# A change to a kernel

A Trainium2 kernel in raw Bass. Each change is traced through the code before it is run; then its result is given, and at the end why.

## The inputs

From the reference program:

~~~python
D_MODEL = 1024
BATCH = 1
SEQ = 256
DEPTH = 2
N_EVEN = (DEPTH + 1) // 2
N_ODD = DEPTH // 2
MLA_HEADS = 8
MLA_Q_RANK = 384
MLA_KV_RANK = 256
MLA_NOPE = 64
MLA_ROPE = 32
MLA_V = 64
MLA_QK = MLA_NOPE + MLA_ROPE
Q_BLOCK = 128
RET_HEADS = 8
RET_DK = 64
RET_DV = 64
RET_CHUNK = 128
RET_DECAY_BASE = 5.0
GLA_HEADS = 4
GLA_DK = 128
GLA_DV = 256
GLA_GATE_RANK = 16
GLA_TAU = 16.0
GLA_CHUNK = 64
D_FF = 2816
CONV_W = 3
ROPE_THETA = 10000.0
EPS = 1e-6
EVEN_SPLIT = (MLA_Q_RANK, MLA_KV_RANK, MLA_ROPE,
              RET_HEADS * RET_DK, RET_HEADS * RET_DK, RET_HEADS * RET_DV, RET_HEADS * RET_DV)
EVEN_IN = MLA_Q_RANK + MLA_KV_RANK + MLA_ROPE + 2 * RET_HEADS * RET_DK + 2 * RET_HEADS * RET_DV
EVEN_OUT = MLA_HEADS * MLA_V + RET_HEADS * RET_DV
ODD_SPLIT = (GLA_HEADS * GLA_DK, GLA_HEADS * GLA_DK, GLA_HEADS * GLA_DV, GLA_HEADS * GLA_DV,
             GLA_GATE_RANK, GLA_GATE_RANK)
ODD_OUT = GLA_HEADS * GLA_DV
GRID_W = 64
CTX_LEN = 256
ATT_HEADS = 8
def setup_inputs(seed=0):
    out = dict(first_inputs(seed))
    for name, value in second_inputs(seed + 1).items():
        if name != "x":
            out[name + "_2"] = value
    return out
def setup_inputs(seed=0):
    import zlib
    import numpy as np
    out = dict(_drawn_inputs(seed))
    spreads = {}
    factors = {'mla_q_norm': 8.0,
     'mla_kv_norm': 8.0,
     'mla_q_head_norm': 8.0,
     'mla_k_head_norm': 8.0,
     'ret_out_norm': 4.107,
     'gla_b_gate_fwd': 3.365,
     'gla_b_gate_bwd': 3.527,
     'gla_out_norm': 3.943,
     'ffn_conv_b': 3.226,
     'norm1_g_2': 7.67,
     'norm2_g_2': 5.42,
     'conv_b_2': 64.0,
     'attn_sink_2': 8.0,
     'g_att_2': 8.0,
     'g_ml_2': 8.0,
     'b_router_2': 6.631,
     'final_g_2': 7.998}
    for name, (base, spread) in spreads.items():
        noise = np.random.default_rng([zlib.crc32(name.encode()), seed]).standard_normal(out[name].shape)
        drawn = base * np.exp(spread * noise) if base else spread * noise
        out[name] = jnp.asarray(drawn.astype(out[name].dtype))
    for name, factor in factors.items():
        out[name] = (out[name] * factor).astype(out[name].dtype)
    return out
~~~

## The kernel

This version passes the check below. Parts that the changes do not touch are left out, as marked.

~~~python
from collections import namedtuple
from contextlib import ExitStack
import numpy as np
import concourse.bass as bass
from concourse import mybir
from concourse.alu_op_type import AluOpType as ALU
ACT = mybir.ActivationFunctionType
AX = mybir.AxisListType
F32 = mybir.dt.float32
I32 = mybir.dt.int32
F32R = mybir.dt.float32r
P = 128
T = 256
TT = T // P
D = 1024
KD = D // P
F = 2816
KF = F // P
EPS = 1e-6
HUGE = 1e30
MH, MQK, MNOPE, MROPE, MV = 8, 96, 64, 32, 64
# ... lines 22 to 24 left out
RH, RD = 8, 64
GH, GK, GV, GC, GR, TAU = 4, 128, 256, 64, 16, 16.0
AH, AG, AD = 8, 2, 64
LH, LK, LV = 4, 64, 128
CAP = 15.0
NE = 8
# ... lines 31 to 35 left out
COLS = {}
NCOLS = 0
# ... lines 38 to 41 left out
    COLS[_name] = NCOLS
# ... lines 43 to 59 left out
NM = 256
# ... lines 61 to 65 left out
    tiles = [weights[p.name][p.at][p.row0:p.row1, p.col0:p.col1].reshape(-1, P, p.col1 - p.col0) for p in parts]
    return np.stack(tiles, 2).transpose(1, 0, 2, 3).reshape(-1)
def expert_pieces(x):
    up = [[Piece(w, (0, x), r * 512, (r + 1) * 512, j * NM, (j + 1) * NM) for w in ("exp_w1_2", "exp_w3_2")]
          for j in range(NP) for r in range(2)]
# ... lines 71 to 74 left out
MOD_PIECES = 48
# ... lines 76 to 81 stand in the diff
    p = np.arange(P)
# ... lines 83 to 122 left out
        self.engine, self.sig, self.order, self.steps, self.told = engine, sig, sig(name), 0, {}
    def step(self, ins):
        ins.then_inc(self.order, 1)
        self.steps += 1
        self.engine.wait_ge(self.order, self.steps)
    def tell(self, ins, name):
        ins.then_inc(self.sig(name), 1)
        self.told[name] = self.told.get(name, 0) + 1
        self.engine.wait_ge(self.sig(name), self.told[name])
    def wait(self, name, n):
        self.engine.wait_ge(self.sig(name), n)
def build(nc, A, out):
    ctx = ExitStack()
    with ctx:
        def sb(name, shape, dt=F32):
            return ctx.enter_context(nc.sbuf_tensor(name, shape, dt))
        sems = {}
        def sig(name):
            if name not in sems:
                sems[name] = ctx.enter_context(nc.semaphore(name))
            return sems[name]
# ... lines 144 to 148 left out
        res = sb("res", [P, 2, KD, T])
        h, h_lo = sb_twice("h", [P, 2, KD, T])
        extra = sb("extra", [P, 2 * KD * T], F32R)
        areaA, areaA_r = sb_twice("areaA", [P, 11280])
        areaB, areaB_r = sb_twice("areaB", [P, 8192])
        temp = sb("temp", [P, 1024])
        cst = sb("cst", [P, NKEEP])
        cols = sb("cols", [P, NCOLS])
        rows = sb("rows", [P, NROWS])
        mods = sb("mods", [P, 2, 48, 2])
        stat = sb("stat", [P, 96])
        passes = sb("passes", [P, 2], I32)
        ps = ctx.enter_context(nc.psum_tensor("ps", [P, 8, 512], F32))
        def keep(name, n):
            return cst[:, CST[name]:CST[name] + n]
# ... lines 164 to 169 stand in the diff
        def area(t, at, *dims):
# ... lines 171 to 224 left out
        g1 = [area(areaA_r, i * KF * T, KF, T) for i in range(2)]
        g2 = area(areaA, 0, KF, 2 * T)
        g2r = [area(areaB_r, 2048 + 4096 * i, 4, 2 * T) for i in range(2)]
# ... lines 228 to 237 left out
        sel8, before, slots, slot = (moe_const[:, a:b] for a, b in ((0, NE * P), (NE * P, NE * P + P),
                                                                    (NE * P + P, NE * P + 2 * P),
                                                                    (NE * P + 2 * P, NE * P + 2 * P + 2)))
# ... lines 241 to 259 left out
        first_split = {}
        block = ctx.enter_context(nc.Block())
        STILES = {0: [2, 3, 0, 1], 1: [2, 3]}
# ... lines 263 to 275 left out
        def _(pe):
            def take(*key, bank=None):
                if bank is None:
                    bank = turn[0] % turn[1]
                    turn[0] += 1
                u = Use(bank, bank_uses[bank])
                bank_uses[bank] += 1
                assert key not in uses, key
                uses[key] = u
                if u.nth:
                    pe.wait_ge(bank_free[bank], u.nth)
                return u
            def full(ins, u):
                ins.then_inc(bank_full[u.bank], 1)
# ... lines 290 to 313 left out
            def mm(o, l, r, start=True, stop=True):
                return pe.matmul(o, l, r, start=start, stop=stop, skip_group_check=True)
            def mm3(o, left, right, start, stop):
# ... lines 317 to 332 stand in the diff
                h_tiles[:] = [h_tiles[1], h_tiles[1] + n * KD]
            def wait_h(hf, k):
                pe.wait_ge(sig("h_lo"), h_tiles[0] + hf * KD + k + 1)
            def project(tag, w, c0, c1, tiles, first=False):
                for j, a in enumerate(range(c0, c1, 512)):
                    b = min(a + 512, c1)
                    us = []
                    for half in range(2):
                        v = split_chunk(Piece(*w, half * 512, (half + 1) * 512, a, b), "p (k c) -> p k c", k=4)
                        for x, t in enumerate(tiles):
                            if half == 0:
                                us.append(take(tag, j, t))
                            for k in range(4):
                                kk = 4 * half + k
                                if first and j == 0:
                                    wait_h(t // 2, kk)
# ... lines 349 to 351 left out
                            if half == 1:
                                full(m, us[x])
# ... lines 354 to 360 stand in the diff
                    for m2 in range(2):
                        u = take(tag, 2 * c + m2)
                        for k in range(KD):
                            if c == 0 and m2 == 0 and k in (0, 4):
                                pe.wait_ge(sig("mixT_ready"), n - (k == 0))
                            m = mm3(ps[:, u.bank, 0:halves * T], lambda s: v[s][:, k, m2 * P:(m2 + 1) * P],
                                    lambda s: hs[s][:, 0:2, k, :] if halves > 1 else hs[s][:, 0, k, :],
# ... lines 368 to 373 stand in the diff
                    for g in range(2):
                        u = take(tag, "mixT", t, g)
                        for j in range(4):
# ... lines 377 to 383 stand in the diff
                    src = [Piece(*w, 0, D, c0 + m0 * P, c0 + (m0 + 1) * P) for w, c0 in (wa, wb)]
# ... lines 385 to 396 stand in the diff
                        for a in range(2):
# ... lines 398 to 406 left out
                if halves == 2:
# ... lines 408 to 429 stand in the diff
                hidden[0] += KF
# ... lines 431 to 470 left out
            def turn_mod(i):
                pe.wait_ge(sig("mod_row"), i + 1)
                u = take("modT", i, bank=6)
                for m2 in range(2):
                    m = mm(ps[:, u.bank, 2 * m2:2 * m2 + 2], modrow[:, i % 2, m2 * P:(m2 + 1) * P], keep("modsel", 2))
                full(m, u)
            filled = [0]
            def fill(n):
                for i in range(filled[0], filled[0] + n):
                    l, c = divmod(i, MOD_PIECES // 2)
                    v = chunk(Piece("w_mod_2", l, 0, D, c * 256, (c + 1) * 256), SLOT, "p (k c) -> p k c", k=8)
                    u = take("mod", i, bank=7)
                    for half in range(2):
                        for strip in range(4):
                            k = 2 * strip + half
                            m = mm(ps[32 * strip:32 * strip + 32, u.bank, 0:256], cond32[:, k, :], v[:, k, :],
                                   half == 0, half == 1)
                    full(m, u)
                    release_with(u)
                    if i:
                        turn_mod(i - 1)
# ... lines 492 to 498 stand in the diff
            fill(FILL["latents"])
# ... lines 500 to 548 left out
            for x in range(RH + 1):
# ... lines 550 to 556 left out
                if x >= 1:
# ... lines 558 to 567 left out
                    if y < RH - 1:
# ... lines 569 to 583 stand in the diff
# ... lines 584 to 614 left out
            for x in range(GH):
# ... lines 616 to 660 left out
# ... lines 661 to 672 stand in the diff
# ... lines 673 to 778 left out
# ... lines 779 to 790 stand in the diff
                us.append(u)
# ... lines 792 to 876 left out
            with pe.Fori(0, n_passes * (NE // 2)) as i:
                for e in range(2):
# ... lines 879 to 906 left out
                    for c in range(KF // 2):
                        v = expert_weights(i, e * CPE + KF + c, "p (k c) -> p k c", k=2)
                        for kk in range(2):
# ... lines 910 to 912 left out
                            for a in range(2):
                                m = mm3(ps[:, 2 + a, :], lambda s: hid[s][:, kt, :],
                                        lambda s: v[s][:, kk, a * 512:(a + 1) * 512], kt == 0, kt == KF - 1)
# ... lines 916 to 922 stand in the diff
            sp.dma_start(cols[:, :], A["cols"]).then_inc(sig("const_loaded"), 16)
            sp.dma_start(rows[:, :], A["rows"].partition_broadcast(P)).then_inc(sig("const_loaded"), 16)
            sp.dma_start(res[:, 0, :, :], A["xT"]).then_inc(sig("x_loaded"), 16)
            at = 0
            for n, (src, view, _, _) in enumerate(chunks):
                if n >= SLOTS:
                    sp.wait_ge(*chunks[n - SLOTS][2])
                end = at + P * size_of(src)
                sp.dma_start(view, A["stream"][at:end].rearrange("(p n) -> p n", p=P)).then_inc(slot_full[n % SLOTS], 16)
                at = end
            def load_expert(pair, n):
                e, c = divmod(n, CPE)
                slot = moe["plan"][n][0]
                sp.dma_start(ring[:, slot, :], A["experts"][pair * 2 + e, c, :, :]).then_inc(slot_full[slot], 16)
            for n in range(SLOTS):
                sp.wait_ge(*chunks[moe["chunk"] + n - SLOTS][2])
                load_expert(0, n)
            sp.wait_ge(sig("passes"), 1)
            last = sp.value_load(passes[0:1, 1:2], min_val=NE // 2 - 1, max_val=NE - 1)
            with sp.Fori(0, last) as i:
                for n in range(SLOTS, 2 * CPE + SLOTS):
                    sem, value, per = moe["plan"][n - SLOTS][2]
                    sp.wait_ge(sem, i * per + value)
                    sp.sem_inc(sig("slot_open"), 1)
                    load_expert((i + n // (2 * CPE)) % (NE // 2), n % (2 * CPE))
            for n in range(SLOTS, 2 * CPE):
                sem, value, per = moe["plan"][n - SLOTS][2]
# ... lines 950 to 955 stand in the diff
# ... lines 956 to 966 left out
            pool.dma_start(areaA[:, 5440:6464], C[:, CST["relp"]:CST["relp"] + 1024]).then_inc(sig("rel_loaded"), 16)
            pool.wait_ge(sig("residual"), 1)
# ... lines 969 to 976 left out
                pool.tensor_tensor(lo, src, hi.bitcast(F32), ALU.subtract).then_inc(sig("hidden_ready"), 1)
# ... lines 978 to 1003 left out
            pool.wait_ge(sig("residual"), 7)
# ... lines 1005 to 1007 left out
            with pool.Fori(0, n_passes * (NE // 2)) as i:
                for e in range(2):
                    for j in range(NP):
# ... lines 1011 to 1015 left out
# ... lines 1016 to 1024 stand in the diff
            return u
        def free(lane, ins, u, name=None):
            ins.then_inc(bank_free[u.bank], 1)
            lane.engine.wait_ge(bank_free[u.bank], u.nth + 1)
            if name:
                lane.engine.sem_inc(sig(name), 1)
# ... lines 1031 to 1054 left out
        def _(act):
# ... lines 1056 to 1069 stand in the diff
                    L.wait("att_m", ITEMS[at.tag] + n + 1)
# ... lines 1071 to 1090 left out
            def hi_upto(n):
                while his[0] < n:
                    weights_hi(his[0])
                    his[0] += 1
# ... lines 1095 to 1110 left out
            def turned_mod(i):
                l, c = divmod(i, MOD_PIECES // 2)
                u = look(act, "modT", i)
                free(L, copy(mods[:, l, 2 * c:2 * c + 2, :], ps[:, u.bank, 0:4].rearrange("p (a b) -> p a b", a=2)), u)
            def fill(n):
                for i in range(filled[0], filled[0] + n):
                    u = look(act, "mod", i)
                    free(L, copy(modrow[:, i % 2, :], ps[:, u.bank, 0:256]), u, "mod_row")
                    if i:
                        turned_mod(i - 1)
                filled[0] += n
# ... lines 1122 to 1130 left out
            L.tell(act.activation(cos, ang, ACT.Sin, scale=0.5), "sin_ready")
# ... lines 1132 to 1138 stand in the diff
            for t in range(TT):
                for i, (a, n) in enumerate(((0, CQ), (CQ, CKV))):
# ... lines 1141 to 1148 stand in the diff
                L.step(act.activation(r, r, ACT.Silu))
            act.sem_inc(sig("rg_ready"), 1)
# ... lines 1151 to 1155 left out
            for half in range(2):
                for t in range(TT):
                    u = look(act, "mla_kv", t, half)
# ... lines 1159 to 1168 stand in the diff
                    u = look(act, "mla", "qT", t, g)
# ... lines 1170 to 1177 left out
                                 ps[:, u.bank, :].rearrange("p (a b) -> p a b", a=4)), u, "ret_T")
# ... lines 1179 to 1210 stand in the diff
            for t in range(TT):
# ... lines 1212 to 1234 left out
            act.sem_inc(sig("gr_ready"), 1)
            for n in range(2 * GH):
                u = look(act, "gla_b", n)
                if n:
                    L.wait("gla_states", n)
# ... lines 1240 to 1259 stand in the diff
                    evacuate(L, copy, hi_upto, j + 2 * i, j + 11, tag, a, b, tiles, 0, dst, "proj_act")
# ... lines 1261 to 1291 left out
                for n, (sq, x, d) in enumerate(lsteps(l)):
# ... lines 1293 to 1297 left out
                    for i in range(ns - 2):
                        L.step(act.activation(lw[n % 2][:, i, :], ps[:, u.bank, 0:T], ACT.Exp,
# ... lines 1300 to 1318 stand in the diff
                        if m >= 2:
# ... lines 1320 to 1352 left out
            with act.Fori(0, n_passes * (NE // 2)) as i:
                expert_hi(i, 0)
                expert_hi(i, 1)
                for e in range(2):
                    for c in range(CPE):
# ... lines 1358 to 1369 left out
                        act.wait_ge(sig("moe_val"), i * (2 * NP) + (n + 1))
# ... lines 1371 to 1377 stand in the diff
            S, TTN, TS, STT = L.step, dve.tensor_tensor, dve.tensor_scalar, dve.scalar_tensor_tensor
            def copy(dst, src):
                return dve.tensor_copy(dst, src)
            def bc(v, axis, shape):
                return v.unsqueeze(axis).broadcast_to(shape)
# ... lines 1383 to 1404 stand in the diff
# ... lines 1405 to 1518 left out
            j = first_split["even_in"]
# ... lines 1520 to 1526 stand in the diff
                    ins = TS(v, v, stat[:, 2 * i + t:2 * i + t + 1], None, ALU.mult)
# ... lines 1528 to 1531 left out
            for t in range(TT):
# ... lines 1533 to 1541 left out
                dve.sem_inc(sig("mla_cT"), 1)
# ... lines 1543 to 1548 left out
            for i, v in enumerate(both):
                S(TTN(sq, v, v, ALU.mult))
# ... lines 1551 to 1557 stand in the diff
                S(TTN(v, v, bc(rows[:, ROWS[g]:ROWS[g] + MQK], 1, [P, 16, MQK]), ALU.mult))
# ... lines 1559 to 1562 left out
                dve.sem_inc(sig("mla_heads"), 1)
# ... lines 1564 to 1593 left out
            for t in range(TT):
# ... lines 1595 to 1597 left out
# ... lines 1598 to 1604 stand in the diff
# ... lines 1605 to 1609 left out
            def add_out(tag):
# ... lines 1611 to 1623 stand in the diff
                    if m >= 2:
                        L.wait("hidden_ready", KF * l + m - 1)
# ... lines 1626 to 1640 left out
# ... lines 1641 to 1647 stand in the diff
# ... lines 1648 to 1670 left out
            for x in range(GH):
                for d in range(2):
# ... lines 1673 to 1688 left out
                    dve.sem_inc(sig("gla_states"), 1)
# ... lines 1690 to 1699 left out
            for t in range(TT):
                v = po[:, t, 0:1024]
# ... lines 1702 to 1708 stand in the diff
# ... lines 1709 to 1712 left out
# ... lines 1713 to 1727 stand in the diff
# ... lines 1728 to 1861 left out
                for t in tiles:
                    for half, dst, nh in ((1, stat[:, 4 * t:4 * t + 4], 4), (0, stat[:, 16 + t:17 + t], 1)):
                        v = mix2[:, t, 512 * half:512 * half + 512]
# ... lines 1865 to 1871 stand in the diff
# ... lines 1872 to 1877 left out
                mixT(f"mix{l}", tiles, lambda f: col("g_att", 4 * l + f) if f < 4 else col("g_ml", 4 * l + f - 4))
                nh = 2 - l
                for m in range(KD):
                    lo_upto(first_split[f"out{l}"] + min(m // 2 + 3, 4))
                    u = look(dve, f"out{l}", m)
                    for hf in range(nh):
# ... lines 1884 to 1886 left out
                        if hf < nh - 1:
# ... lines 1888 to 1893 stand in the diff
                norm(nh, lambda hf, k: gated(l, 4, hf, k), lambda hf, k: gated(l, 3, hf, k), split=l == 0)
                if l == 0:
# ... lines 1896 to 1904 left out
                    for hf in range(2):
                        for q in range(4):
                            u = look(dve, "ffn2", "down", hf, q)
                            for i in range(2):
# ... lines 1909 to 1912 left out
# ... lines 1913 to 1919 stand in the diff
# ... lines 1920 to 2014 left out
            for q in range(4):
                u = look(dve, "moe_acc", q)
                for i in range(2):
# ... lines 2018 to 2021 left out
# ... lines 2022 to 2028 stand in the diff
# ... lines 2029 to 2070 left out
~~~

## The check

Each version is built for the chip and then run in the instruction-level simulator with its race detector on. The run must end, and the outputs must be finite and agree with the reference within bounds. A version can fail by a data race, a semaphore race, a deadlock, NaN or inf, wrong values, a read of memory that it has not written, or a refusal by the build. The simulator fills memory that was never written with NaN and refuses most reads of bytes that still belong to an earlier tile. The race detector takes semaphore waits and drains, with what follows from them, as order. Queue order serves between TensorE's matmuls and transposes, except in the row-tile case below; on another engine it does not order a compute instruction's write after an earlier compute instruction's read, whatever the distance. It also counts as data races, when nothing orders them, two engines on one PSUM bank and 32-partition quadrant, reads included; two matmuls from different row tiles of one tiling mode into one bank and quadrant; and two Pool instructions in which different Q7 cores both read or both write the same 16 partitions, the cores being counted from each operand's start partition. A wait on an engine's compute instruction covers its earlier compute instructions. Most reads of SBUF or PSUM bytes last written under another tensor's name are refused, padding included.

## Change 1, to the kernel above

~~~diff
--- before.py
+++ after.py
@@ -76,6 +76,10 @@
 FILL = {"start": 3, "latents": 2, "heads": 7, "attention": 16, "ret_rope": 3, "even_mix": 2, "ffn0": 1, "odd": 1,
         "gla_gates": 2, "gla": 8, "odd_mix": 2, "ffn1": 1}
 assert sum(FILL.values()) == MOD_PIECES
+ONE = [(0, q) for q in range(4)]
+NORM = {"even": ONE, "ffn0": ONE, "odd": ONE, "ffn1": ONE, "n1_0": [(1, q) for q in range(4)] + ONE,
+        "n2_0": [(hf, q) for q in range(4) for hf in range(2)], "n1_1": ONE + [(1, q) for q in range(4)],
+        "n2_1": ONE, "final": ONE}
 MIXED = {"even": 0, "odd": 2, "mix0": 4, "mix1": 8}
 def constants():
     c = np.zeros((P, NCST), np.float32)
@@ -164,6 +168,8 @@
         def col(name, i):
             return cols[:, COLS[name] + i:COLS[name] + i + 1]
         ident, ones = keep("ident", P), keep("ones", P)
+        rstds = areaA[:, 10368:10880]
+        warm = sb("warm", [P, 1])
         eps = keep("eps", 1)
         hflat = h[:, :, :, :].rearrange("p a k t -> p (a k t)")
         spare = h[:, 1, :, :].rearrange("p k t -> p (k t)")
@@ -317,16 +323,22 @@
                 mm(o, left(0), right(0), start, False)
                 mm(o, left(0), right(1), False, False)
                 return mm(o, left(1), right(0), False, stop)
-            def sum_squares(tag, halves):
-                pe.wait_ge(sig("squares_ready"), norm_count[0] + 1)
-                norm_count[0] += 1
-                u = take("norm", tag, bank=4 if tag == "final" else None)
-                n = len(halves)
-                for k in range(KD):
-                    m = mm(ps[:, u.bank, 0:n * T], ones, h[:, 0:n, k, :] if n > 1 else h[:, 0, k, :],
-                           k == 0, k == KD - 1)
-                full(m, u)
-            norm_count = [0]
+            squared = [0]
+            def sum_squares(tag, a=0, b=None):
+                steps = NORM[tag]
+                for i in range(a, len(steps) if b is None else b):
+                    if i == 0:
+                        sum_squares.u = take("norm", tag, bank=4 if tag == "final" else None)
+                    u, hf = sum_squares.u, steps[i][0]
+                    squared[0] += 1
+                    pe.wait_ge(sig("square"), squared[0])
+                    for kk in range(2):
+                        m = mm(ps[:, u.bank, hf * T:(hf + 1) * T], ones, temp[:, (2 * (i % 2) + kk) * T:(2 * (i % 2) + kk + 1) * T],
+                               i == 0 and kk == 0, kk == 1 and hf not in [x[0] for x in steps[i + 1:]])
+                    if i < len(steps) - 1:
+                        m.then_inc(sig("square_used"), 1)
+                    else:
+                        full(m, u)
             hs = (h_hi, h_lo)
             h_tiles = [0, 0]
             def h_split(n):
@@ -354,7 +366,7 @@
                         if half == 0:
                             release(m)
                     release_with(us[-1])
-            def out_project(tag, w, halves, n):
+            def out_project(tag, w, halves, n, norm):
                 first_split[tag] = len(splits)
                 for c in range(4):
                     v = split_chunk(Piece(*w, 0, D, c * 256, (c + 1) * 256), "p (k c) -> p k c", k=8)
@@ -368,6 +380,8 @@
                                     k == 0, k == KD - 1)
                         full(m, u)
                     release_with(u)
+                    if c in (1, 2):
+                        sum_squares(norm, (c - 1) * halves, c * halves)
             def transpose_mix(tag, src, tiles):
                 for t in tiles:
                     pe.wait_ge(sig("mix_ready"), MIXED[tag] + t + 1)
@@ -377,7 +391,7 @@
                             f = 4 * g + j
                             m = pe.transpose(ps[:, u.bank, j * P:(j + 1) * P], src[:, t, f * P:(f + 1) * P], ident)
                         full(m, u)
-            def ffn(tag, wa, wb, wd, halves, first_bank):
+            def ffn(tag, wa, wb, wd, halves, early=lambda: None):
                 first_split[tag] = len(splits)
                 h_split(halves)
                 for m0 in range(KF):
@@ -385,12 +399,12 @@
                     v = split_chunk(src, "p (k a c) -> p k a c", k=8, a=2)
                     if halves == 1:
                         u = take(tag, "up", m0, bank=m0 % 4)
-                        for a in range(2):
-                            for k in range(KD):
-                                if m0 == 0 and a == 0:
-                                    wait_h(0, k)
+                        for k in range(KD):
+                            if m0 == 0:
+                                wait_h(0, k)
+                            for a in range(2):
                                 m = mm3(ps[:, u.bank, a * T:(a + 1) * T], lambda s: v[s][:, k, a, :],
-                                        lambda s: hs[s][:, 0, k, :], k == 0, k == KD - 1)
+                                        lambda s: hs[s][:, 0, k, :], k == 0 and a == 0, k == KD - 1)
                         full(m, u)
                         release_with(u)
                     else:
@@ -408,22 +422,27 @@
                     ffn2_down.append(len(chunks))
                 for c in range(KF // 2):
                     v = split_chunk(Piece(*wd, c * 256, (c + 1) * 256, 0, D), "p (k c) -> p k c", k=2)
-                    for kk in range(2):
+                    tail = c == KF // 2 - 1
+                    if tail:
+                        early()
+                    every = [(hf, m0) for hf in range(halves) for m0 in range(KD)]
+                    order = [(kk, x) for x in every for kk in range(2)] if tail else [(kk, x) for kk in range(2) for x in every]
+                    pe.wait_ge(sig("hidden_ready"), hidden[0] + 2 * c + (2 if tail else 1))
+                    for n, (kk, (hf, m0)) in enumerate(order):
                         kt = 2 * c + kk
-                        pe.wait_ge(sig("hidden_ready"), hidden[0] + kt + 1)
-                        for hf in range(halves):
-                            for m0 in range(KD):
-                                if (hf, m0 // 2) not in us:
-                                    us[hf, m0 // 2] = take(tag, "down", hf, m0 // 2, bank=(4 + m0 // 2 + 4 * hf) % 8)
-                                u = us[hf, m0 // 2]
-                                m = mm3(ps[:, u.bank, (m0 % 2) * T:(m0 % 2 + 1) * T],
-                                        lambda s: v[s][:, kk, m0 * P:(m0 + 1) * P],
-                                        lambda s: (g1[s][:, kt, :] if halves == 1
-                                                   else g2r[s][:, kt % 4, hf * T:(hf + 1) * T]),
-                                        kt == 0 and m0 % 2 == 0, kt == KF - 1)
-                                if kt == KF - 1 and m0 % 2 == 1:
-                                    full(m, u)
-                    if c < KF // 2 - 1:
+                        if not tail and n == len(every):
+                            pe.wait_ge(sig("hidden_ready"), hidden[0] + kt + 1)
+                        if (hf, m0 // 2) not in us:
+                            us[hf, m0 // 2] = take(tag, "down", hf, m0 // 2, bank=(4 + m0 // 2 + 4 * hf) % 8)
+                        u = us[hf, m0 // 2]
+                        m = mm3(ps[:, u.bank, (m0 % 2) * T:(m0 % 2 + 1) * T],
+                                lambda s: v[s][:, kk, m0 * P:(m0 + 1) * P],
+                                lambda s: (g1[s][:, kt, :] if halves == 1
+                                           else g2r[s][:, kt % 4, hf * T:(hf + 1) * T]),
+                                kt == 0 and m0 % 2 == 0, kt == KF - 1)
+                        if kt == KF - 1 and m0 % 2 == 1:
+                            full(m, u)
+                    if not tail:
                         release(m)
                     else:
                         release_with(u)
@@ -492,7 +511,7 @@
                 filled[0] += n
             pe.wait_ge(sig("cond_ready"), 1)
             fill(FILL["start"])
-            sum_squares("even", [0])
+            sum_squares("even")
             first_split["even_in"] = len(splits)
             h_split(1)
             project("even_in", ("w_in_even", 0), 0, EVEN["end"], range(TT), True)
@@ -569,15 +588,20 @@
                         m.then_inc(sig("ret_pv"), 1)
             fill(FILL["even_mix"])
             transpose_mix("even", mix0, range(TT))
-            out_project("even_out", ("w_out_even", 0), 1, 2 * (MIXED["even"] + TT))
+            out_project("even_out", ("w_out_even", 0), 1, 2 * (MIXED["even"] + TT), "ffn0")
             def first_ffn(l):
                 fill(FILL[f"ffn{l}"])
-                sum_squares(f"ffn{l}", [0])
+                if l == 1:
+                    turn_mod(MOD_PIECES - 1)
+                sum_squares(f"ffn{l}", 2)
                 up = ("ffn_w_up", l)
-                ffn(f"ffn{l}", (up, 0), (up, F), ("ffn_w_down", l), 1, 4)
+                if l == 0:
+                    ffn("ffn0", (up, 0), (up, F), ("ffn_w_down", 0), 1)
+                else:
+                    ffn("ffn1", (up, 0), (up, F), ("ffn_w_down", 1), 1, lambda: sum_squares("n1_0", 0, 4))
             first_ffn(0)
             fill(FILL["odd"])
-            sum_squares("odd", [0])
+            sum_squares("odd")
             first_split["odd_in"] = len(splits)
             h_split(1)
             project("odd_in", ("w_in_odd", 0), 0, ODD["end"], range(TT), True)
@@ -661,12 +685,11 @@
                 full(m, u)
             fill(FILL["odd_mix"])
             transpose_mix("odd", po, range(TT))
-            out_project("odd_out", ("w_out_odd", 0), 1, 2 * (MIXED["odd"] + TT))
+            out_project("odd_out", ("w_out_odd", 0), 1, 2 * (MIXED["odd"] + TT), "ffn1")
             first_ffn(1)
-            turn_mod(MOD_PIECES - 1)
             turn[1] = 8
             for l in range(2):
-                sum_squares(f"n1_{l}", [0, 1])
+                sum_squares(f"n1_{l}", 4 if l == 0 else 0)
                 w = ("w_in_2", l)
                 xs, both = range(TT), range(4)
                 first_split[f"in{l}"] = len(splits)
@@ -779,12 +802,12 @@
                 turn[0] = 0
                 tiles = both if l == 0 else xs
                 transpose_mix(f"mix{l}", mix2, tiles)
-                out_project(f"out{l}", ("w_out_2", l), 2 if l == 0 else 1, 2 * (MIXED[f"mix{l}"] + len(tiles)))
-                sum_squares(f"n2_{l}", [0, 1] if l == 0 else [0])
+                out_project(f"out{l}", ("w_out_2", l), 2 if l == 0 else 1, 2 * (MIXED[f"mix{l}"] + len(tiles)), f"n2_{l}")
+                sum_squares(f"n2_{l}", 4 if l == 0 else 2)
                 if l == 1:
                     pe.wait_ge(sig("h_ready"), 8)
                 else:
-                    ffn("ffn2", (("ffn_w1_2", 0), 0), (("ffn_w3_2", 0), 0), ("ffn_w2_2", 0), 2, 4)
+                    ffn("ffn2", (("ffn_w1_2", 0), 0), (("ffn_w3_2", 0), 0), ("ffn_w2_2", 0), 2)
             us = []
             for t in range(TT):
                 u = take("router", t)
@@ -916,7 +939,7 @@
                         m.then_inc(sig("moe_down"), 1)
             pe.wait_ge(sig("yexp"), n_passes * NE + 1)
             scatter(n_passes * NE, True)
-            sum_squares("final", [0])
+            sum_squares("final")
         @block.sync
         def _(sp):
             sp.dma_start(cst[:, :], A["consts"][:, 0:NKEEP]).then_inc(sig("const_loaded"), 16)
@@ -950,6 +973,10 @@
                 sp.wait_ge(sem, last * per + value)
                 sp.sem_inc(sig("slot_open"), 1)
                 load_expert(NE // 2 - 1, n)
+            for i in range(4):
+                sp.wait_ge(sig("out_ready"), i + 1)
+                sp.dma_start(out[:, 2 * i:2 * i + 2, :], h[:, 0, 2 * i:2 * i + 2, :]).then_inc(sig("out_stored"), 16)
+            sp.wait_ge(sig("out_stored"), 64)
         @block.gpsimd
         def _(pool):
             C = A["consts"]
@@ -1016,9 +1043,6 @@
                         pool.wait_ge(sig("moe_hi"), i * (2 * NP) + (n + 1))
                         pool.tensor_tensor(lo, mturn[:, n % 2, :], hi.bitcast(F32),
                                            ALU.subtract).then_inc(sig("moe_hidden"), 1)
-            pool.wait_ge(sig("out_ready"), 1)
-            pool.dma_start(out, h[:, 0, :, :]).then_inc(sig("out_stored"), 16)
-            pool.wait_ge(sig("out_stored"), 16)
         def look(engine, *key):
             u = uses[key]
             engine.wait_ge(bank_full[u.bank], u.nth + 1)
@@ -1056,14 +1080,35 @@
             L = Lane(act, sig, "act_step")
             def copy(dst, src):
                 return act.activation(dst, src, ACT.Copy)
-            def rstd(dst, src, n):
-                L.step(act.activation(dst, src, ACT.Ln, bias=eps, scale=1.0 / n))
-            def norm(tag, n, before):
-                act.wait_ge(*before)
-                L.tell(act.activation(h[:, 0:n, :, :], res[:, 0:n, :, :], ACT.Square), "squares_ready")
-                u = look(act, "norm", tag)
-                free(L, act.activation(temp[:, 0:n * T], ps[:, u.bank, 0:n * T], ACT.Ln, bias=eps, scale=1.0 / D), u)
-                L.tell(act.activation(temp[:, 0:n * T], temp[:, 0:n * T], ACT.Exp, scale=-0.5), "rstd_ready")
+            added = [0]
+            def squares(tag, a=0, b=None):
+                steps = NORM[tag]
+                for i in range(a, len(steps) if b is None else b):
+                    hf, q = steps[i]
+                    if tag == "even":
+                        L.wait("x_loaded", 16)
+                    elif tag == "n1_0" and hf == 1:
+                        L.wait("ctx_loaded", 16)
+                    else:
+                        added[0] += 1
+                        L.wait("res_part", added[0])
+                    if i >= 2:
+                        L.wait("square_used", squares.before + i - 1)
+                    L.tell(act.activation(temp[:, 512 * (i % 2):512 * (i % 2) + 512],
+                                          res[:, hf, 2 * q:2 * q + 2, :].rearrange("p a b -> p (a b)"), ACT.Square),
+                           "square")
+                    if i == len(steps) - 1:
+                        squares.before += len(steps) - 1
+            squares.before = 0
+            def preload(function):
+                L.step(act.activation(warm[:, :], ones[:, 0:1], function))
+            def root(tag, a=0):
+                squares(tag, a)
+                u, n = look(act, "norm", tag), T * len({hf for hf, _ in NORM[tag]})
+                free(L, act.activation(rstds[:, 0:n], ps[:, u.bank, 0:n], ACT.Sqrt, bias=eps, scale=1.0 / D), u,
+                     "root_ready")
+            def rstd(v, n):
+                L.step(act.activation(v, v, ACT.Sqrt, bias=eps, scale=1.0 / n))
             def attend(at):
                 k0 = at.keys
                 for n, (t, hd) in enumerate(at.items):
@@ -1132,7 +1177,8 @@
             fill(FILL["start"])
             j = first_split["even_in"]
             hi_upto(j + 2)
-            norm("even", 1, (sig("x_loaded"), 16))
+            preload(ACT.Sqrt)
+            root("even")
             h_rounded(1)
             evacuate(L, copy, hi_upto, j, j + 12, "even_in", 0, EVEN["end"], range(TT), 0, lambda t, a, b: pe_[:, t, a:b], "proj_act")
             L.wait("proj_dve", PROJ["even_in"])
@@ -1141,8 +1187,8 @@
                     L.step(act.activation(spare[:, 0:n], pe_[:, t, a:a + n], ACT.Square,
                                           accum_out=stat[:, 2 * i + t:2 * i + t + 1]))
             for i, n in enumerate((CQ, CKV)):
-                rstd(stat[:, 2 * i:2 * i + 2], stat[:, 2 * i:2 * i + 2], n)
-            L.tell(act.activation(stat[:, 0:4], stat[:, 0:4], ACT.Exp, scale=-0.5), "mla_c_rstd")
+                rstd(stat[:, 2 * i:2 * i + 2], n)
+            act.sem_inc(sig("mla_c_rstd"), 1)
             fill(FILL["latents"])
             for t in range(TT):
                 r = pe_[:, t, EVEN["rg"]:EVEN["end"]]
@@ -1159,10 +1205,12 @@
                     dst = kv[:, t, 4 * half:4 * half + 4, :].rearrange("p a b -> p (a b)")
                     free(L, copy(dst, ps[:, u.bank, :]), u)
             act.sem_inc(sig("mla_qkv"), 1)
+            preload(ACT.Sqrt)
             fill(2)
             L.wait("mla_sumsq", 1)
-            rstd(stat[:, 0:32], stat[:, 0:32], MQK)
-            L.tell(act.activation(stat[:, 0:32], stat[:, 0:32], ACT.Exp, scale=-0.5), "mla_rstd")
+            rstd(stat[:, 0:32], MQK)
+            act.sem_inc(sig("mla_rstd"), 1)
+            preload(ACT.Exp)
             fill(FILL["heads"] - 2)
             for t in range(TT):
                 for g in range(2):
@@ -1179,32 +1227,44 @@
             for x in range(RH):
                 L.wait("ret_e", x + 1)
                 L.tell(act.activation(decay[:, x % 2, :, :], decay[:, x % 2, :, :], ACT.Exp), "ret_d")
+            preload(ACT.Sqrt)
             L.wait("ret_sumsq", 1)
-            rstd(stat[:, 0:16], stat[:, 0:16], RD)
-            L.tell(act.activation(stat[:, 0:16], stat[:, 0:16], ACT.Exp, scale=-0.5), "ret_rstd")
-            def project_out(tag, mix, tiles, gain):
+            rstd(stat[:, 0:16], RD)
+            act.sem_inc(sig("ret_rstd"), 1)
+            def project_out(tag, mix, tiles, gain, norm, n, after=None):
                 j = first_split[tag]
                 hi_upto(j + 2)
                 mixT_hi(mix, tiles, gain)
                 hi_upto(j + 4)
+                squares(norm, 0, n)
+                if after is not None:
+                    hi_upto(after + 1)
+                squares(norm, n, 2 * n)
+                if after is not None:
+                    hi_upto(after + 2)
+                root(norm, 2 * n)
             fill(FILL["even_mix"])
-            project_out("even_out", "even", range(TT), lambda f: col("ret_g", f - 4) if f >= 4 else None)
+            project_out("even_out", "even", range(TT), lambda f: col("ret_g", f - 4) if f >= 4 else None,
+                        "ffn0", 1, first_split["ffn0"])
             def ffn1(l):
                 fill(FILL[f"ffn{l}"])
+                if l == 1:
+                    turned_mod(MOD_PIECES - 1)
+                    act.sem_inc(sig("mod_done"), 1)
                 j = first_split[f"ffn{l}"]
-                hi_upto(j + 2)
-                norm(f"ffn{l}", 1, (sig("residual"), 1 + 2 * l))
                 h_rounded(1)
                 for m in range(CPE):
                     hi_upto(j + min(m + 3, CPE))
                     if m < KF:
                         L.wait("conv1", KF * l + m + 1)
                         L.tell(act.activation(fsil[:, m % 2, 0:T], fconv[:, m % 2, 0:T], ACT.Silu), "silu1")
+                    if m == KF:
+                        preload(ACT.Sqrt)
             ffn1(0)
             fill(FILL["odd"])
             j = first_split["odd_in"]
             hi_upto(j + 2)
-            norm("odd", 1, (sig("residual"), 2))
+            root("odd")
             h_rounded(1)
             evacuate(L, copy, hi_upto, j, j + 14, "odd_in", 0, ODD["end"], range(TT), 0, lambda t, a, b: po[:, t, a:b], "proj_act")
             L.wait("proj_dve", PROJ["odd_in"])
@@ -1240,20 +1300,19 @@
                 L.step(act.activation(gex[:, 0:2, :], ps[:, u.bank, :].rearrange("p (a b) -> p a b", a=2), ACT.Exp))
                 free(L, act.activation(gex[:, 2, :], ps[:, u.bank, T:2 * T], ACT.Exp, scale=-1.0), u, "gla_ex")
                 fill(FILL["gla"] // (2 * GH))
+            preload(ACT.Sqrt)
             L.wait("gla_sumsq", 1)
-            rstd(stat[:, 0:8], stat[:, 0:8], GV)
-            L.tell(act.activation(stat[:, 0:8], stat[:, 0:8], ACT.Exp, scale=-0.5), "gla_rstd")
+            rstd(stat[:, 0:8], GV)
+            act.sem_inc(sig("gla_rstd"), 1)
             fill(FILL["odd_mix"])
-            project_out("odd_out", "odd", range(TT), lambda f: col("gla_g", f))
+            project_out("odd_out", "odd", range(TT), lambda f: col("gla_g", f), "ffn1", 1,
+                        first_split["ffn1"])
             ffn1(1)
-            turned_mod(MOD_PIECES - 1)
-            act.sem_inc(sig("mod_done"), 1)
+            squares("n1_0", 0, 4)
             for l in range(2):
-                if l == 0:
-                    L.wait("ctx_loaded", 16)
                 j = first_split[f"in{l}"]
                 hi_upto(j + 2)
-                norm(f"n1_{l}", 2, (sig("residual"), 4 + 2 * l))
+                root(f"n1_{l}", 4 if l == 0 else 0)
                 h_rounded(2)
                 before, after = in_stages(l)
                 for i, (tag, a, b, tiles, dst) in enumerate(before):
@@ -1300,19 +1359,20 @@
                                               bias=lc[:, STILES[sq][i], 0, d, x:x + 1], scale=-1.0))
                     act.sem_inc(bank_free[u.bank], 1)
                     act.sem_inc(sig("lexp"), 1)
+                preload(ACT.Sqrt)
                 L.wait("merge_sumsq", l + 1)
-                rstd(stat[:, 0:16], stat[:, 0:16], LV)
-                rstd(stat[:, 16:20], stat[:, 16:20], 512)
-                L.tell(act.activation(stat[:, 0:20], stat[:, 0:20], ACT.Exp, scale=-0.5), "merge_rstd")
+                rstd(stat[:, 0:16], LV)
+                rstd(stat[:, 16:20], 512)
+                act.sem_inc(sig("merge_rstd"), 1)
                 project_out(f"out{l}", f"mix{l}", range(4) if l == 0 else range(TT),
-                            lambda f: col("g_att", 4 * l + f) if f < 4 else col("g_ml", 4 * l + f - 4))
-                if l == 0:
-                    hi_upto(first_split["ffn2"] + 2)
-                norm(f"n2_{l}", 2 - l, (sig("residual"), 5 + 2 * l))
+                            lambda f: col("g_att", 4 * l + f) if f < 4 else col("g_ml", 4 * l + f - 4),
+                            f"n2_{l}", 2 - l, first_split["ffn2"] if l == 0 else None)
                 if l == 0:
                     h_rounded(2)
                     for m in range(CPE):
                         hi_upto(first_split["ffn2"] + min(m + 3, CPE))
+                        if m == KF:
+                            preload(ACT.Sqrt)
                         if m >= KF:
                             continue
                         u = look(act, "ffn2", "up", m, 0)
@@ -1371,7 +1431,8 @@
                         act.activation(msil[:, b, :], ps[:, b, 0:NM], ACT.Silu).then_inc(sig("moe_silu"), 1)
                         if c // 2:
                             turned(i, n - 1)
-            norm("final", 1, (sig("residual"), 8))
+            preload(ACT.Sqrt)
+            root("final")
         @block.vector
         def _(dve):
             L = Lane(dve, sig, "dve_step")
@@ -1383,22 +1444,30 @@
             norms = [0]
             def norm(n, gain, shift=None, name="h_ready", split=False):
                 norms[0] += 1
-                L.wait("rstd_ready", norms[0])
+                rs = rstds[:, 0:n * T]
+                L.wait("root_ready", norms[0])
+                S(dve.reciprocal(rs, rs))
                 for i in range(n * KD):
                     hf, k = divmod(i, KD)
                     if shift:
                         if k % 4 == 0:
                             S(TTN(h[:, hf, k:k + 4, :], res[:, hf, k:k + 4, :],
-                                  bc(temp[:, hf * T:(hf + 1) * T], 1, [P, 4, T]), ALU.mult))
+                                  bc(rs[:, hf * T:(hf + 1) * T], 1, [P, 4, T]), ALU.mult))
                         ins = TS(h[:, hf, k, :], h[:, hf, k, :], gain(hf, k), shift(hf, k), ALU.mult, ALU.add)
                     else:
                         ins = STT(out=h[:, hf, k, :], in0=res[:, hf, k, :], scalar=gain(hf, k),
-                                  in1=temp[:, hf * T:(hf + 1) * T], op0=ALU.mult, op1=ALU.mult)
+                                  in1=rs[:, hf * T:(hf + 1) * T], op0=ALU.mult, op1=ALU.mult)
                     if split:
                         L.tell(ins, "h_raw")
                     else:
                         S(ins)
-                dve.sem_inc(sig(name), 1)
+                    if name == "out_ready" and k % 2:
+                        dve.sem_inc(sig(name), 1)
+                if name != "out_ready":
+                    dve.sem_inc(sig(name), 1)
+            def inverted(name, n, v):
+                L.wait(name, n)
+                S(dve.reciprocal(v, v))
             def weights_lo(j):
                 s, n = splits[j] % SLOTS, size_of(chunks[splits[j]][0])
                 L.wait("weights_hi", j + 1)
@@ -1520,7 +1589,7 @@
             lo_upto(j + 2)
             norm(1, lambda hf, k: col("mix_even", k), split=True)
             evacuate(L, copy, lo_upto, j, j + 12, "even_in", 0, EVEN["end"], range(TT), 1, lambda t, a, b: pe_[:, t, a:b], "proj_dve")
-            L.wait("mla_c_rstd", 1)
+            inverted("mla_c_rstd", 1, stat[:, 0:4])
             for t in range(TT):
                 for i, (a, n) in enumerate(((0, CQ), (CQ, CKV))):
                     v = pe_[:, t, a:a + n]
@@ -1551,7 +1620,7 @@
                 ins = dve.tensor_reduce(stat[:, 16 * i:16 * i + 16], sq, AX.X, ALU.add)
                 S(ins)
             dve.sem_inc(sig("mla_sumsq"), 1)
-            L.wait("mla_rstd", 1)
+            inverted("mla_rstd", 1, stat[:, 0:32])
             t1, t2 = (area(spare, 1536 + 256 * i, TT, MH, 16) for i in range(2))
             for i, (v, v4, g) in enumerate(((both[0], qh, "qh"), (both[1], kx, "kh"))):
                 S(TTN(v, v, bc(stat[:, 16 * i:16 * i + 16], 2, [P, 16, MQK]), ALU.mult))
@@ -1598,7 +1667,7 @@
                 S(dve.tensor_reduce(stat[:, 8 * t:8 * t + 8], temp[:, 512:1024].rearrange("p (a b) -> p a b", a=8),
                                     AX.X, ALU.add))
             dve.sem_inc(sig("ret_sumsq"), 1)
-            L.wait("ret_rstd", 1)
+            inverted("ret_rstd", 1, stat[:, 0:16])
             L.wait("rg_ready", 1)
             for t in range(TT):
                 v = mix0[:, t, 512:1024]
@@ -1611,13 +1680,26 @@
                 for m in range(KD):
                     lo_upto(first_split[tag] + min(m // 2 + 3, 4))
                     u = look(dve, tag, m)
-                    free(L, TTN(res[:, 0, m, :], ps[:, u.bank, 0:T], res[:, 0, m, :], ALU.add), u)
+                    free(L, TTN(res[:, 0, m, :], ps[:, u.bank, 0:T], res[:, 0, m, :], ALU.add), u,
+                         "res_part" if m % 2 else None)
                 dve.sem_inc(sig("residual"), 1)
             add_out("even_out")
+            def modulations():
+                L.wait("mod_done", 1)
+                bm = cols[:, COLS["b_mod"]:COLS["b_mod"] + 96]
+                m = mods[:, :, :, :].rearrange("p l c x -> p (l c) x")
+                S(TTN(m, m, bc(bm, 2, [P, 96, 2]), ALU.add))
+                for l in range(2):
+                    for j, name in ((1, "norm1"), (4, "norm2")):
+                        g = cols[:, COLS[name] + 8 * l:COLS[name] + 8 * l + 8]
+                        m = mods[:, l, 8 * j:8 * j + 8, :]
+                        S(STT(out=m, in0=m, scalar=1.0, in1=bc(g, 2, [P, 8, 2]), op0=ALU.add, op1=ALU.mult))
             def ffn1(l):
                 j = first_split[f"ffn{l}"]
                 lo_upto(j + 2)
                 norm(1, lambda hf, k: col("ffn", 8 * l + k), split=True)
+                if l == 1:
+                    modulations()
                 def product(m):
                     u = uses[f"ffn{l}", "up", m]
                     L.wait("silu1", KF * l + m + 1)
@@ -1641,7 +1723,7 @@
                 for q in range(4):
                     u = look(dve, f"ffn{l}", "down", 0, q)
                     v = res[:, 0, 2 * q:2 * q + 2, :].rearrange("p a b -> p (a b)")
-                    free(L, TTN(v, ps[:, u.bank, :], v, ALU.add), u)
+                    free(L, TTN(v, ps[:, u.bank, :], v, ALU.add), u, "res_part")
                 dve.sem_inc(sig("residual"), 1)
             ffn1(0)
             j = first_split["odd_in"]
@@ -1702,7 +1784,7 @@
                 S(TTN(temp[:, :], v, v, ALU.mult))
                 S(dve.tensor_reduce(stat[:, 4 * t:4 * t + 4], temp[:, :].rearrange("p (a b) -> p a b", a=4), AX.X, ALU.add))
             dve.sem_inc(sig("gla_sumsq"), 1)
-            L.wait("gla_rstd", 1)
+            inverted("gla_rstd", 1, stat[:, 0:8])
             L.wait("gr_ready", 1)
             for t in range(TT):
                 v = po[:, t, 0:1024]
@@ -1713,15 +1795,6 @@
             mixT("odd", range(TT), lambda f: col("gla_g", f))
             add_out("odd_out")
             ffn1(1)
-            L.wait("mod_done", 1)
-            bm = cols[:, COLS["b_mod"]:COLS["b_mod"] + 96]
-            m = mods[:, :, :, :].rearrange("p l c x -> p (l c) x")
-            S(TTN(m, m, bc(bm, 2, [P, 96, 2]), ALU.add))
-            for l in range(2):
-                for j, name in ((1, "norm1"), (4, "norm2")):
-                    g = cols[:, COLS[name] + 8 * l:COLS[name] + 8 * l + 8]
-                    m = mods[:, l, 8 * j:8 * j + 8, :]
-                    S(STT(out=m, in0=m, scalar=1.0, in1=bc(g, 2, [P, 8, 2]), op0=ALU.add, op1=ALU.mult))
             def gated(l, j, hf, m):
                 return mods[:, l, 8 * j + m, hf:hf + 1]
             for l in range(2):
@@ -1865,7 +1938,7 @@
                         S(TTN(temp[:, 512:1024], v, v, ALU.mult))
                         S(dve.tensor_reduce(dst, temp[:, 512:1024].rearrange("p (a b) -> p a b", a=nh), AX.X, ALU.add))
                 dve.sem_inc(sig("merge_sumsq"), 1)
-                L.wait("merge_rstd", l + 1)
+                inverted("merge_rstd", l + 1, stat[:, 0:20])
                 L.wait("o_ready", l + 1)
                 for t in tiles:
                     v = mix2[:, t, 512:1024]
@@ -1888,6 +1961,8 @@
                             S(ins)
                         else:
                             free(L, ins, u)
+                        if m % 2:
+                            dve.sem_inc(sig("res_part"), 1)
                 dve.sem_inc(sig("residual"), 1)
                 if l == 0:
                     lo_upto(first_split["ffn2"] + 2)
@@ -1913,7 +1988,7 @@
                                 if i == 0:
                                     S(ins)
                                 else:
-                                    free(L, ins, u)
+                                    free(L, ins, u, "res_part")
                     dve.sem_inc(sig("residual"), 1)
             L.tell(dve.memset(temp[:, 0:512], 0.0), "zero_ready")
             iota = cst[:, CST["iota8"]:CST["iota8"] + 8]
@@ -2022,7 +2097,7 @@
                     if i == 0:
                         S(ins)
                     else:
-                        free(L, ins, u)
+                        free(L, ins, u, "res_part")
             dve.sem_inc(sig("residual"), 1)
             norm(1, lambda hf, k: col("final", k), name="out_ready")
     return [c[0] for c in chunks]
~~~

### Trace

1. The diff, hunk by hunk.
 - `NORM` lists (half, quarter) steps per norm.
 - `rstds` is areaA[10368:10880]; `warm` is a new [P,1] tensor.
 - PE `sum_squares` becomes partial, reads `temp`, waits `square` and increments `square_used`.
 - `out_project` calls it after c=1 and c=2.
 - `ffn` reorders its k/a loops and the tail of its down loop, and gains `early`.
 - PE call sites: `first_ffn` now calls `turn_mod(MOD_PIECES - 1)` (bank 6) for l==1, before `sum_squares`; n1_0 begins inside the tail of ffn1; the old later `turn_mod` is removed.
 - The output DMA moves from Pool to SP in four parts, on `out_ready` 1 to 4.
 - ACT: `squares`, `preload`, `root` (`root_ready`); `rstd` uses Sqrt; `project_out` ends in `root`; the `turned_mod` of the last piece moves into ffn1.
 - DVE: reciprocals, `inverted`, `res_part` increments, `modulations` moved into ffn1(1).

2. `temp` double buffer. Step i writes half i%2, last read by PE at step i-2. ACT waits `square_used >= squares.before + i - 1`. In a four-step norm PE increments at i=0,1,2. Step 2 waits for before+1, the increment of step 0. Step 3 waits for before+2, that of step 1. `squares.before` then grows by 3, which equals PE's increments. For n2_0 (eight steps), step 7 waits for before+6, PE's increment at i=5. Steps 0 and 1 have no such wait, but `root` of the previous norm has waited for the full bank, which the last matmul signals. PE's reads are covered.

3. Accumulation flags. Only i==0, kk==0 starts a group. For n2_0 the first hf=1 matmul comes at i=1 with start False, into columns 256:512 of the same bank. The Trainium skill (PSUM) says that the starting matmul clears the bits of the whole bank over the written quadrants, and that a matmul without it overwrites where the bit is clear. So hf=1 overwrites first and adds afterwards. In the ffn up group the start is now k==0 and a==0 only; a=1, k=0 finds clear bits in the same way. Correct.

4. `res_part`. `add_out` increments at m=1,3,5,7, four times, through `free`, after DVE has waited on its own bank_free. The m-1 instruction was waited on too. ffn down increments four times, once per bank. ACT's `added` advances once per such step and skips even and the context half of n1_0. For ffn0 it waits for 1 to 4, for odd 5 to 8, for ffn1 9 to 12. Writer and reader of `res` match.

5. `rstds` inside areaA. `g1[1]` spans 5632:11264, so it overlaps kt 18 to 20. ACT writes `rstds` in `root("odd")` only after the norm bank is full. That needs all four ffn0 down banks added, so the g1 reads have finished. Pool refills g1 only after DVE products, which follow DVE's norm in program order, each step being waited on. These uses are ordered. Other occupants of those columns are in lines left out.

6. `warm` and `preload`. It reads `ones` in cst and writes one column with `L.step`. ACT is a legal reader and writer of SBUF. Successive writes are separated by the step wait. The growth is one column.

7. ACT and PE around even_out. ACT's `project_out` does `squares(norm, 0, 1)`, `squares(norm, 1, 2)`, then `root(norm, 2)`, whose `look(act, "norm", tag)` waits for PE's full. PE does c=0,1, step 0, c=2, step 1, c=3, then `first_ffn(0)`: `fill(FILL["ffn0"])`, then `sum_squares("ffn0", 2)`. ACT's matching fill comes only after `root`. Can PE finish its fill alone?
 - The FILL counts up to even_mix are 3+2+7+16+3+2 = 33, so this fill is piece i=33.
 - `take("mod", 33, bank=7)` needs piece 32 freed, which ACT did in its even_mix fill.
 - `turn_mod(32)` waits for `mod_row >= 33`; ACT has copied pieces 0 to 32, so it is 33.
 - `take("modT", 32, bank=6)` needs modT 31 freed, and ACT did `turned_mod(31)` with piece 32.
 PE passes and reaches `sum_squares("ffn0", 2)`. This norm closes. A single-piece fill is just tolerable in this crossed order.

8. The same crossing at odd_out, where l==1 adds a call. Counts: ffn0 brings 34, odd 35, gla_gates 37, gla 45, odd_mix 47, ffn1 48. PE in `first_ffn(1)`:
 - `fill(1)` handles piece 47: mod 47 goes to bank 7 (piece 46 freed), and `turn_mod(46)` needs `mod_row >= 47`, which holds.
 - Then `if l == 1: turn_mod(MOD_PIECES - 1)`, that is `turn_mod(47)`, whose first line is `pe.wait_ge(sig("mod_row"), i + 1)`, a wait for 48.
 - Only afterwards comes `sum_squares("ffn1", 2)`, whose last matmul does `full(m, u)`.

9. Who makes `mod_row` 48? The increment printed is in ACT's `fill`: `free(L, copy(modrow...), u, "mod_row")`, for piece 47. Could ACT have done piece 47 earlier? `filled` starts each call where the last one ended, the ffn1 fill is one piece, and the total is asserted to be 48. A piece 47 taken earlier would leave this fill looking up piece 48, which PE never takes. So ACT's copy of piece 47 is in `ffn1(1)`: `fill(FILL[f"ffn{l}"])`.

10. What does ACT need before that line? `project_out("odd_out", ..., "ffn1", 1, first_split["ffn1"])` precedes `ffn1(1)` and ends with `root(norm, 2 * n)`. There `squares("ffn1", 2)` tells `square` for steps 2 and 3. Step 2 needs `square_used` from step 0 and step 3 that of step 1, both issued inside PE's `out_project`, so both can proceed. Then `look(act, "norm", "ffn1")` waits for the norm bank's full count. PE supplies it only at step i=3 of the norm, beyond `turn_mod(47)`.

11. The cycle: PE waits for `mod_row >= 48`; ACT's increment lies behind `look` of norm ffn1; the full of that bank lies behind PE's wait. DVE cannot break it: its ffn1 norm waits for `root_ready`, which ACT also gives only after that look. Pool and SP do not increment either semaphore in any printed line. In the old code the last `turn_mod` came after the whole ffn on both engines, so this wait did not stand before the norm. The hang occurs on every schedule.

12. Remaining places.
 - `early()` in ffn1 takes a rotating bank for n1_0 while down sums hold 4 to 7; a rotation of 4 or 5 would also hang, but the rotation count is in lines left out. It lies after the cycle above.
 - SP output: `out_ready` counts 1 to 4 and the four 16-increments sum to 64, after `S(ins)` of each odd k. Closed.
 - `modulations` waits for `mod_done`, also behind the cycle.

13. Weighing. The checked pieces before odd_out close: `temp` rotation, flags, `res_part` and the ffn0 crossing. Nothing printed races or reads unwritten bytes before that point. The certain and first fault is the PE/ACT cycle at the ffn1 norm. The forecast is a deadlock.

Verdict before the run: it deadlocks (chance of passing: 4 in 100).

### Result

The version deadlocked.

~~~text
DeadlockException: Deadlock detected!
simulate(): machine quiescent with 27 timeline(s) still parked — deadlock:
  core 0 I-12591: parked on SemWait { wait: SyncWait { sync_type: semaphore, id: 100, ant_name: Some("bank0_full"), wait_mode: sem_ge_imm, wait_value: Some(38), wait_reg: None }, receive_overhead_ns: 0 }
  core 0 I-13760: parked on SemWait { wait: SyncWait { sync_type: semaphore, id: 189, ant_name: Some("h_hi"), wait_mode: sem_ge_imm, wait_value: Some(25), wait_reg: None }, receive_overhead_ns: 35 }
  core 0 I-15558: parked on SemWait { wait: SyncWait { sync_type: semaphore, id: 105, ant_name: Some("bank5_full"), wait_mode: sem_ge_imm, wait_value: Some(25), wait_reg: None }, receive_overhead_ns: 8 }
[cut]
~~~

## Trying a fix

Step 11 found this cycle. In the cut message, `bank5_full` 25 is likely ACT's `look` of norm ffn1, `h_hi` 25 Pool behind it, and `bank0_full` 38 SP. `turn_mod(47)` must follow that norm. Bank 5 also settles step 12: four takes later n1_0 likely gets held bank 4, so it needs another bank.

~~~diff
--- before.py
+++ after.py
@@ -329,5 +329,5 @@
                 for i in range(a, len(steps) if b is None else b):
                     if i == 0:
-                        sum_squares.u = take("norm", tag, bank=4 if tag == "final" else None)
+                        sum_squares.u = take("norm", tag, bank={"final": 4, "n1_0": 2}.get(tag))
                     u, hf = sum_squares.u, steps[i][0]
                     squared[0] += 1
@@ -592,7 +592,7 @@
             def first_ffn(l):
                 fill(FILL[f"ffn{l}"])
+                sum_squares(f"ffn{l}", 2)
                 if l == 1:
                     turn_mod(MOD_PIECES - 1)
-                sum_squares(f"ffn{l}", 2)
                 up = ("ffn_w_up", l)
                 if l == 0:
~~~

PE now fills the norm bank before waiting for `mod_row` 48, so ACT leaves `root`, copies piece 47 and frees bank 6 after `turned_mod(47)`. Bank 2 last held up piece 18, which DVE frees without the down sums, so `early()` can start. Later rotations, up to the next `turn[0] = 0`, shift by one bank. The risk is what the hang hid: `rstds` or `temp` against areaA and `temp` users in left-out lines, in the second layers and the mixture of experts. Chance of passing: 73 in 100.

The patched version passed the check.

The run confirms that the two edits together end the hang; the patched version was not run on a chip. Moving `turn_mod(MOD_PIECES - 1)` behind `sum_squares` cures the cycle, giving up only the turn's place before the norm. The bank edit was not tested alone: "also settles step 12" is too strong, since the rotation length stands in left-out lines. `fill(FILL[f"ffn{l}"])` is still crossed with `root` and tolerates one piece only.

## Why change 1 failed

The deciding rule comes from the code: `turn_mod` must not wait for an increment that stands behind the wait it blocks. The first kernel was protected because its scalar queue ran `fill` before `norm`, and both queues did the last turn after the ffn. A chip would hang too, since its engines run separate instruction streams joined only by semaphores.

The trace in hindsight. Steps 8 to 11 decided it, and they hold. Recounted, the fill totals 33, 34, 35, 37, 45, 47 and 48 hold, as do the `res_part` ranges and kt 18 to 20. The result is the forecast deadlock, and the wait for `h_hi` 25 places the stop at the norm of ffn1, past odd's norm, if `h_hi`, whose increments are in left-out lines, counts tiles as `wait_h` counts `h_lo`. Step 12's doubt about the n1_0 bank rested on a left-out rotation count, and no run tests it alone; the patched version fixes that bank at 2, outside the down sums' banks 4 to 7, so it cannot have that fault. Step 5 left other users of the `rstds` columns open; only the simulator pass speaks to them.

To carry over. When a wait moves ahead of a paired step on one engine, as the norm's did ahead of the fill, list both queues' waits in order and count the semaphore: the last piece, with no later one to delay its turn, needs its own copy done first.
